# A change to a kernel

A Trainium2 kernel in Tile. Each change is traced through the code before it is run; then its result is given, and at the end why.

## The inputs

From the reference program:

~~~python
D_MODEL = 1024
BATCH = 1
SEQ = 256
DEPTH = 2
N_A_LAYERS = DEPTH // 2
N_B_LAYERS = DEPTH - N_A_LAYERS
EPS = 1e-6
NEG_INF = -1e30
ROPE_THETA = 10000.0
GLA_HEADS = 4
GLA_DK = D_MODEL // (2 * GLA_HEADS)
GLA_DV = D_MODEL // GLA_HEADS
GLA_GATE_RANK = 16
GLA_TAU = 16.0
GLA_CHUNK = 64
GLA_IN = 2 * GLA_HEADS * GLA_DK + 2 * GLA_HEADS * GLA_DV + GLA_GATE_RANK
NSA_HEADS = 16
NSA_KV_HEADS = 4
NSA_GROUP = NSA_HEADS // NSA_KV_HEADS
NSA_HEAD_DIM = D_MODEL // NSA_HEADS
CMP_BLOCK = 32
CMP_STRIDE = 16
CMP_HIDDEN = 4 * NSA_HEAD_DIM
SEL_BLOCK = 64
SEL_TOPK = 16
WINDOW = 512
NSA_QCHUNK = 32
NSA_IN = NSA_HEADS * NSA_HEAD_DIM + 3 * NSA_HEADS
NSA_KV_OUT = 6 * NSA_KV_HEADS * NSA_HEAD_DIM
FORCE_SCORE = 1e4
FFN_DIM = 2816
CONV_WIDTH = 3
gather_blocks = jax.vmap(jax.vmap(lambda blocks, ix: blocks[ix]))
DEPTH_2 = 1
CHUNK = 64
N_META = 16
D_MIX = D_MODEL
M_HEADS = 4
M_HEAD_DIM = (D_MIX // 2) // M_HEADS
M_WIDTH = M_HEADS * M_HEAD_DIM
CONV_W = 4
F_HEADS = 8
def setup_inputs(seed=0):
    out = dict(first_inputs(seed))
    for name, value in second_inputs(seed + 1).items():
        if name != "x":
            out[name + "_2"] = value
    return out
def setup_inputs(seed=0):
    import zlib
    import numpy as np
    out = dict(_drawn_inputs(seed))
    spreads = {}
    factors = {'gla_norm': 3.693,
     'kv_norm': 8.0,
     'cmp_pe_k': 8.0,
     'cmp_pe_v': 6.925,
     'norm_mix_2': 4.118,
     'b_igate_2': 64.0,
     'm_out_norm_2': 21.805,
     'f_q_norm_2': 8.0,
     'f_k_norm_2': 8.0,
     'norm_ffn_2': 22.996}
    for name, (base, spread) in spreads.items():
        noise = np.random.default_rng([zlib.crc32(name.encode()), seed]).standard_normal(out[name].shape)
        drawn = base * np.exp(spread * noise) if base else spread * noise
        out[name] = __import__('jax').numpy.asarray(drawn.astype(out[name].dtype))
    for name, factor in factors.items():
        out[name] = (out[name] * factor).astype(out[name].dtype)
    return out
~~~

## The kernel

This version passes the check below. Parts that the changes do not touch are left out, as marked.

~~~python
from contextlib import ExitStack
import concourse.bass as bass
import concourse.tile as tile
from concourse import mybir
F32 = mybir.dt.float32
F32R = mybir.dt.float32r
BF = mybir.dt.bfloat16
I32 = mybir.dt.int32
U32 = mybir.dt.uint32
AF = mybir.ActivationFunctionType
ALU = mybir.AluOpType
AX = mybir.AxisListType.X
PSUM = bass.MemoryType.PSUM
D = 1024
KT = 8
T = 256
NMETA = 16
L2 = T + NMETA
FF = 2816
NF = FF // 128
EPS = 1e-6
NEG = -1e30
class Pack:
    def __init__(self):
        self.parts, self.at, self.n = [], {}, 0
    def add(self, name, a):
        import numpy as np
        a = np.asarray(a, dtype=np.float32).reshape(128, -1)
        self.at[name] = (self.n, self.n + a.shape[1])
        self.n += a.shape[1]
        self.parts.append(a)
    def array(self):
        import numpy as np
        return np.ascontiguousarray(np.concatenate(self.parts, axis=1))
GAINS = ("mix0", "gla", "ffn0", "kv", "mix1", "ffn1", "fin", "mix2", "ffn2")
GLA_LEVELS = (64, 32, 16, 8, 4, 2, 1)
MASKED = (16, 8, 4, 2, 1)
def prep(inp):
# ... lines 39 to 41 left out
    def cols(v):
        return v.reshape(-1, 128).T
    def wunits(w):
        k, f = w.shape
        return np.ascontiguousarray(w.reshape(k // 128, 128, f // 128, 128).transpose(2, 1, 0, 3)).reshape(f // 128, 128, k)
    def tunits(w):
        k, f = w.shape
        return np.ascontiguousarray(w.reshape(k // 256, 2, 128, f // 512, 512).transpose(3, 0, 2, 1, 4)).reshape(f // 512 * (k // 256), 128, 1024)
    A = {}
# ... lines 51 to 64 left out
    PG = Pack()
# ... lines 66 to 83 left out
    PN = Pack()
# ... lines 85 to 87 left out
    PN.add("cos", np.tile(np.cos(ang), (4, 1)))
    PN.add("sin", np.tile(np.sin(ang), (4, 1)))
# ... lines 90 to 119 left out
    PM = Pack()
# ... lines 121 to 142 left out
class Net:
    RAW, SPL = 4, 4
    TT = ((0, 128), (128, 128))
    TM = ((0, NMETA), (NMETA, 128), (NMETA + 128, 128))
    def __init__(self, tc, A, at, stack):
# ... lines 148 to 156 left out
        self.pp = stack.enter_context(tc.tile_pool(name="ps", bufs=8, space=PSUM))
# ... lines 158 to 163 left out
    def pool(self, name, stack=None, side=None):
        return (stack or self.es).enter_context(self.tc.tile_pool(name=name, bufs=1, side=side, reuse_waits="tile"))
    def t(self, pool, shape, dt=F32, tag=None, bufs=None):
        self.k += 1
        kw = {}
        if tag:
            kw["tag"] = tag
        if bufs:
            kw["bufs"] = bufs
        return pool.tile(shape, dt, name=f"{tag or 'v'}_{self.k}", **kw)
    def ps(self):
        self.k += 1
        return self.pp.tile([128, 512], F32, name=f"ps_{self.k}", tag="ps")
    def consts(self, name, pool):
        n = self.A[name].shape[1]
        t = self.t(pool, [128, n])
        self.nc.scalar.dma_start(t, self.A[name])
        self.ctiles[name] = t
    def cc(self, what, src="c0"):
        a, b = self.at[src][what]
        return self.ctiles[src][:, a:b]
    def tick(self, n=1):
        for _ in range(n):
            while self.bg:
                try:
                    next(self.bg[0])
                    break
                except StopIteration:
                    self.bg.pop(0)
    def drain(self):
        while self.bg:
            self.tick()
    def unit(self, ap):
        nc = self.nc
        raw = self.t(self.wp, [128, 1024], F32, tag="raw", bufs=self.RAW)
        nc.sync.dma_start(raw, ap)
        hi = self.t(self.wp, [128, 1024], F32R, tag="whi", bufs=self.SPL)
        nc.scalar.activation(hi, raw, AF.Copy)
        lo = self.t(self.wp, [128, 1024], F32R, tag="wlo", bufs=self.SPL)
        nc.vector.tensor_sub(lo, raw, hi.bitcast(F32))
        return hi, lo
    def split(self, hi, lo, src):
        self.nc.scalar.activation(hi, src, AF.Copy)
        self.nc.vector.tensor_sub(lo, src, hi.bitcast(F32))
    def mm3(self, o, lh, ll, rh, rl, first, last):
        nc = self.nc
        nc.tensor.matmul(o, lh, rh, start=first, stop=False)
        nc.tensor.matmul(o, lh, rl, start=False, stop=False)
        nc.tensor.matmul(o, ll, rh, start=False, stop=last)
    def unit_w(self, ap, xh, xl, n, o):
        hi, lo = self.unit(ap)
        for k in range(KT):
            s = slice(k * 128, (k + 1) * 128)
            self.mm3(o, hi[:, s], lo[:, s], xh[:, k, :n], xl[:, k, :n], k == 0, k == KT - 1)
    def gemm_w(self, units, xh, xl, n, evac, per=1, ticks=1):
        p = None
        for i in range(units.shape[0]):
            if i % per == 0:
                p = self.ps()
            self.unit_w(units[i], xh, xl, n, p[:, (i % per) * n:(i % per) * n + n])
            self.tick(ticks)
            if i % per == per - 1:
                evac(i // per, p)
# ... lines 227 to 239 left out
    def root(self, pool, v, n, scale):
        r = self.t(pool, [128, n])
        self.nc.gpsimd.tensor_scalar(r, v, scale, EPS, op0=ALU.mult, op1=ALU.add)
        self.nc.gpsimd.tensor_tensor(r, r, self.neg[:, :n], op=ALU.pow)
        return r
# ... lines 245 to 258 left out
    def open_right(self, gains, extra=()):
        self.right = ExitStack()
        self.rp = self.pool(f"right{self.k}", self.right, "right")
        self.gains = {}
        for g in gains:
            t = self.gains[g] = self.t(self.rp, [128, D])
            i = GAINS.index(g)
            self.nc.scalar.dma_start(t, self.A["gains"][i:i + 1].to_broadcast([128, D]))
    def close_right(self):
        self.right.close()
    def xt(self, pool=None, n=T, tag="xt"):
        return [self.t(pool or self.ap, [128, KT, n], F32R, tag=tag + c, bufs=1) for c in "hl"]
    def turn_half(self, xn, hi, lo, k, at):
        p = self.ps()
        for j in range(4):
            self.nc.tensor.transpose(p[:, j * 128:(j + 1) * 128], xn[:, j * 128:(j + 1) * 128], self.ident)
        src = p.rearrange("p (k t) -> p k t", k=4)
        self.split(hi[:, k:k + 4, at:at + 128], lo[:, k:k + 4, at:at + 128], src)
    class Norm:
        def __init__(self, net, x, dests, at=0):
            self.n, self.x, self.dests, self.at = net, x, dests, at
            self.src = x
            self.ss = net.t(net.rp, [128, 4])
            self.xn = {}
        def half(self, t, g):
            return self.x[:, t, g * 512:(g + 1) * 512]
        def square(self, ss, t, g, x):
            sq = self.n.t(self.n.rp, [128, 512], BF, tag="sq", bufs=1)
            self.n.nc.vector.scalar_tensor_tensor(sq, x, 1.0 / D, x, op0=ALU.mult, op1=ALU.mult, accum_out=ss[:, 2 * t + g:2 * t + g + 1])
        def stat(self, t, g):
            self.square(self.ss, t, g, self.half(t, g))
        def pow(self, v):
            r = self.n.t(self.n.rp, [128, 1], tag="nr", bufs=4)
            self.n.nc.gpsimd.tensor_tensor(r, v, self.n.neg[:, 0:1], op=ALU.pow)
            return r
        def root(self, t):
            v = self.n.t(self.n.rp, [128, 1], tag="nv", bufs=4)
            self.n.nc.gpsimd.tensor_scalar(v, self.ss[:, 2 * t:2 * t + 1], self.ss[:, 2 * t + 1:2 * t + 2], EPS, op0=ALU.add, op1=ALU.add)
            return self.pow(v)
        def scale(self, t, i):
            for g in range(2):
                c = slice(g * 512, (g + 1) * 512)
                xn = self.xn[t, g, i] = self.n.t(self.n.rp, [128, 512], tag="xn", bufs=3)
                self.n.nc.vector.scalar_tensor_tensor(xn, self.src[:, t, c], self.rs[t], self.n.gains[self.dests[i][0]][:, c],
                                                      op0=ALU.mult, op1=ALU.mult)
        rs = {}
        def start(self, t):
            self.rs = {**self.rs, t: self.root(t)}
            self.scale(t, 0)
        def turn(self, t, g, i=0):
            _, hi, lo = self.dests[i]
            self.n.turn_half(self.xn[t, g, i], hi, lo, 4 * g, self.at + t * 128)
        def second(self):
            for t in range(2):
                self.scale(t, 1)
                yield
                for g in range(2):
                    self.turn(t, g, 1)
                    yield
    class Norm2(Norm):
        def __init__(self, net, x, dests, at):
            super().__init__(net, x, dests, at)
            self.s2 = net.t(net.rp, [128, 4])
            self.src = net.t(net.rp, [128, 2, D])
        def square(self, ss, t, g, x):
            sq = self.n.t(self.n.rp, [128, 512], BF, tag="sq", bufs=1)
            self.n.nc.scalar.activation(sq, x, AF.Square, scale=1.0 / 32.0, accum_out=ss[:, 2 * t + g:2 * t + g + 1])
        def stat(self, t, g):
            c = slice(g * 512, (g + 1) * 512)
            self.n.nc.vector.tensor_mul(self.src[:, t, c], self.half(t, g), self.n.gains["fin"][:, c])
            self.square(self.ss, t, g, self.half(t, g))
            self.square(self.s2, t, g, self.src[:, t, c])
        def root(self, t):
            nc = self.n.nc
            r = self.r = super().root(t)
            v = self.n.t(self.n.rp, [128, 1], tag="nv", bufs=4)
            nc.gpsimd.tensor_scalar(v, self.s2[:, 2 * t:2 * t + 1], self.s2[:, 2 * t + 1:2 * t + 2], r, op0=ALU.add, op1=ALU.mult)
            nc.gpsimd.tensor_scalar(v, v, r, EPS, op0=ALU.mult, op1=ALU.add)
            r2 = self.pow(v)
            nc.gpsimd.tensor_mul(r2, r2, r)
            return r2
        def start(self, t):
            super().start(t)
            self.n.nc.scalar.activation(self.x[:, t], self.src[:, t], AF.Copy, scale=self.r)
    def add_half(self, nrm, t, g, p):
        h = nrm.half(t, g)
        self.nc.vector.tensor_add(h, p, h)
        nrm.stat(t, g)
    class Residual:
        def __init__(self, net, units, xh, xl):
            self.n, self.units, self.xh, self.xl = net, units, xh, xl
            self.ps = None
            self.done = 0
        def prod(self, ps, t, u, un):
            hi, lo = un
            for j in range(2):
                k, s = 2 * u + j, slice(512 * j, 512 * j + 512)
                a = slice(t * 128, t * 128 + 128)
                self.n.mm3(ps[t], self.xh[:, k, a], self.xl[:, k, a], hi[:, s], lo[:, s], k == 0, k == KT - 1)
        def step(self):
            if not self.ps:
                self.ps = [self.n.ps() for _ in range(2)]
            un = self.n.unit(self.units[self.done])
            for t in range(2):
                self.prod(self.ps, t, self.done, un)
            self.done += 1
        def finish(self, nrm, fill=None):
            n = self.n
            while self.done < 4:
                self.step()
                n.tick()
            for t in range(2):
# ... lines 371 to 391 left out
        def prod(i):
            a = slice(tt[i][0], tt[i][0] + 128)
            for u in range(4):
                for j in range(2):
                    k, s = 2 * u + j, slice(512 * j, 512 * j + 512)
                    self.mm3(ps[i], xh[:, k, a], xl[:, k, a], un[u][0][:, s], un[u][1][:, s], k == 0, k == KT - 1)
        for i in range(len(tt) - 1):
            prod(i)
        def rest():
            prod(len(tt) - 1)
            return ps
# ... lines 403 to 419 left out
    def gla(self):
        nc = self.nc
        with ExitStack() as es:
# ... lines 423 to 439 left out
            E = {}
# ... lines 441 to 443 left out
            def view(a, m):
                return a.rearrange("p (n u m) -> p n u m", u=2, m=m)
# ... lines 446 to 465 left out
            def decay(m):
                n = 512 // m
                e = E[m] = self.t(sp, [128, 1024])
                ev, bv = view(e, m), view(bf, m)
                r = bv[:, :, 0, m - 1:m].to_broadcast([128, n, m])
                nc.vector.tensor_sub(ev[:, :, 0], r, bv[:, :, 0])
                nc.vector.tensor_sub(ev[:, :, 1], bv[:, :, 1], r)
                nc.scalar.activation(e, e, AF.Exp, scale=1.0 / 16.0)
            def evac_a(i, p):
                if i == 0:
                    nc.vector.tensor_copy(aT, p[:16, :T])
                    self.bg.append(decays())
                    return
                w, h = divmod(i - 1, 4)
                if w == 0:
                    nc.scalar.activation(qk[:, 0, h], p[:, :T], AF.Copy)
                else:
                    nc.scalar.activation(qk[:, 1, h], p[:, :T], AF.Copy, scale=128.0 ** -0.5)
# ... lines 484 to 562 left out
            def evac_b(g, ps):
                for t in range(2):
                    s = slice((g % 2) * 512, (g % 2) * 512 + 512)
                    if g < 2:
                        nc.scalar.activation(v[:, t, s], ps[t], AF.Copy)
                    else:
                        nc.scalar.activation(rg[:, t, s], ps[t], AF.Silu)
# ... lines 570 to 577 left out
    def ffn(self, l, after, lead):
        nc = self.nc
        with ExitStack() as es:
# ... lines 581 to 603 left out
            def prod(f, t, g):
                hi, lo = un[f]
                s, w = slice(t * 128, t * 128 + 128), slice(512 * g, 512 * g + 512)
                self.mm3(ps[t][g], gh[:, f, s], gl[:, f, s], hi[:, w], lo[:, w], f == 0, f == NF - 1)
            un = {}
            LAST = 4
# ... lines 610 to 641 left out
    def load_w1(self, i):
        if i < 8:
            n, i = "kv"[i // 4], i % 4
            w = self.w1[n, i] = self.t(self.rp, [128, 4, 256])
            self.nc.sync.dma_start(w, self.A[f"cw1{n}"][:, 4 * i:4 * i + 4])
    def before_nsa(self):
        self.open_right(["kv", "mix1"])
        self.consts("cn", self.kp)
        self.kh, self.kl = self.xt(self.rp, tag="kt")
        self.w1 = {}
        return lambda: self.Norm(self, self.x, [("kv", self.kh, self.kl), ("mix1", self.xh, self.xl)])
    def nsa(self):
        nc = self.nc
        cn = lambda n: self.cc(n, "cn")
        with ExitStack() as es:
# ... lines 657 to 672 left out
            gt = self.t(sp, [128, 2, 48])
            pcT = self.t(sp, [128, 2, T])
            mm = lambda o, l, rr, first=False, last=False: nc.tensor.matmul(o, l, rr, start=first, stop=last, skip_group_check=True)
            def rope(dst, raw):
                p = self.ps()
                nc.tensor.matmul(p, cn("rot"), raw.rearrange("p j t -> p (j t)"), start=True, stop=True)
                u = self.t(sp, [128, 2, T], tag="rp", bufs=1)
                nc.vector.tensor_mul(u, p.rearrange("p (j t) -> p j t", j=2), cn("sin")[:, None, :].to_broadcast([128, 2, T]))
                nc.gpsimd.tensor_mul(dst, raw, cn("cos")[:, None, :].to_broadcast([128, 2, T]))
                nc.vector.tensor_add(dst, dst, u)
            def rope_later(*a):
                yield
                rope(*a)
                yield
            xs = {}
            def spread(n, raw):
                yield
                xx = xs[n] = [self.t(sp, [128, 520]) for i in range(2)]
                nc.gpsimd.memset(xx[1][:, 512:], 0.0)
                for e in range(2):
                    p = self.ps()
                    nc.tensor.matmul(p, cn(f"dup{e}"), raw.rearrange("p j t -> p (j t)"), start=True, stop=True)
                    src = p.rearrange("p (j b s u) -> p j b s u", j=2, b=16, u=2)
                    for par in range(2):
                        r = slice(64 * par, 64 * par + 64)
                        for i in range(2):
                            nc.vector.tensor_add(xx[i][:, :512].rearrange("p (j e b s) -> p j e b s", j=2, e=2, s=8)[r, :, e],
                                                 src[r, :, :, :, par],
                                                 cn(f"pe{n}")[r, 8 * i:8 * i + 8][:, None, None, :].to_broadcast([64, 2, 16, 8]))
                yield
            def compress(n):
                xx = xs[n]
                ph = self.ps()
                for jj in range(16):
                    src = xx[jj // 8].rearrange("p (n s) -> p n s", s=8)[:, jj // 8:jj // 8 + 64, jj % 8]
                    for u in range(2):
                        mm(ph[:, u * 64:(u + 1) * 64], w1[n, jj // 4][:, jj % 4, u * 128:(u + 1) * 128], src, jj == u == 0, jj == 15)
                    if jj % 4 == 3:
                        yield
                gT = self.t(sp, [128, 2, 64], tag="geT", bufs=1)
                nc.scalar.activation(gT.rearrange("p u n -> p (u n)"), ph[:, :128], AF.Gelu_apprx_tanh)
                yield
                p = self.ps()
                if n == "k":
                    for u in range(2):
                        nc.tensor.matmul(p[:, :64], cn("w2k")[:, u * 128:(u + 1) * 128], gT[:, u], start=u == 0, stop=u == 1)
                    for par in range(2):
                        r = slice(64 * par, 64 * par + 64)
                        nc.vector.tensor_copy(kc[r, :, par, :15], p[r, :64].rearrange("p (j u n) -> p j u n", j=2, u=2)[:, :, par, :15])
                    yield
                    return
                for h in range(4):
                    for u in range(2):
                        nc.tensor.matmul(p[:15, h * 64:(h + 1) * 64], gT[:, u, h * 16:h * 16 + 15], cn("w2v")[:, u * 64:(u + 1) * 64],
                                         start=u == 0, stop=u == 1)
                nc.vector.tensor_copy(vc[:15], p[:15, :256])
                yield
                p = self.ps()
                nc.tensor.matmul(p[:, :256], cn("rep")[:16], vc, start=True, stop=True)
                for j in range(2):
                    nc.vector.tensor_mul(vblk[:, 4 * j:4 * j + 4],
                                         p[:, j * 128:(j + 1) * 128].rearrange("p (u d) -> p u d", u=2)[:, None].to_broadcast([128, 4, 2, 64]),
                                         cn("blk").rearrange("p (g u) -> p g u", u=2)[:, :, :, None].to_broadcast([128, 4, 2, 64]))
                yield
            def evac_kv(i, p):
                raw = self.t(sp, [128, 2, T], tag="kraw", bufs=2)
                nc.scalar.activation(raw.rearrange("p j t -> p (j t)"), p, AF.Copy)
                self.bg.insert(0, spread("kv"[i], raw) if i < 2 else rope_later(kT[:, i - 2], raw))
                if i < 2:
                    self.bg.append(compress("kv"[i]))
            ps = self.rest()
            for t in range(2):
                nc.scalar.activation(vs[:, t], ps[t], AF.Copy)
            sec = self.nrm.second()
            self.bg.append(sec)
            self.gemm_w(self.A["kv_a"], kh, kl, T, evac_kv, per=2, ticks=2)
            for _ in sec:
                pass
            p = self.ps()
            self.unit_w(self.A["nsa_q"][0], xh, xl, T, p[:, :T])
            def gates(p):
                e = self.t(sp, [48, T])
                nc.scalar.activation(e, p[:48, :T], AF.Exp, scale=-1.0)
                yield
                p = self.ps()
                for t in range(2):
                    nc.tensor.transpose(p[:, t * 48:(t + 1) * 48], e[:, t * 128:(t + 1) * 128], self.ident[:48, :48])
                gf = gt.rearrange("p t c -> p (t c)")
                nc.vector.tensor_scalar(gf, p[:, :96], 1.0, None, op0=ALU.add)
                nc.vector.reciprocal(gf, gf)
                yield
            self.bg.append(gates(p))
            def comp(j):
                pc = [self.ps() for _ in range(2)]
                ct = self.t(sp, [128, T], tag="ct", bufs=1)
                for i in range(2):
                    for g in range(2):
                        f = 2 * i + g
                        nc.tensor.matmul(pc[i][32 * f:32 * f + 32, :T], kc[:, j].rearrange("p u n -> p (u n)"), qT[:, 4 * j + f],
                                         start=True, stop=True, tile_position=(0, 32 * f))
                    a = slice(64 * i, 64 * i + 64)
                    nc.scalar.activation(ct[a], pc[i][a, :T], AF.Copy)
                yield
                p = self.ps()
                for t in range(2):
                    nc.tensor.transpose(p[:, t * 128:(t + 1) * 128], ct[:, t * 128:(t + 1) * 128], self.ident)
                sc = self.t(sp, [128, 2, 8, 16], tag="csc", bufs=1)
                full = [128, 2, 8, 16]
                m = self.t(sp, [128, 16], tag="cm", bufs=1)
                flat = sc.rearrange("p t h n -> p (t h) n")
                mk = lambda n: cn(n).rearrange("p (t n) -> p t n", t=2)[:, :, None].to_broadcast(full)
                mb = m[:, :, None].to_broadcast([128, 16, 16])
                nc.vector.tensor_add(sc, p[:, :256].rearrange("p (t h n) -> p t h n", t=2, h=8), mk("cmask"))
                nc.vector.tensor_reduce(m, flat, axis=AX, op=ALU.max)
                nc.vector.tensor_sub(flat, flat, mb)
                nc.scalar.activation(sc, sc, AF.Exp)
                yield
                nc.vector.tensor_mul(sc, sc, mk("cones"))
                nc.vector.tensor_reduce(m, flat, axis=AX, op=ALU.add)
                nc.vector.tensor_scalar(m, m, 1e-30, None, op0=ALU.max)
                nc.vector.reciprocal(m, m)
                m3 = m.rearrange("p (t h) -> p t h", t=2)
                nc.vector.tensor_mul(m3, m3, gt[:, :, 8 * j:8 * j + 8])
                nc.vector.tensor_mul(flat, flat, mb)
                yield
                p = self.ps()
                for t in range(2):
                    nc.tensor.transpose(p[:, t * 128:(t + 1) * 128], sc[:, t].rearrange("p h n -> p (h n)"), self.ident)
                nc.scalar.activation(pcT[:, j], p[:, :T], AF.Copy)
                yield
            S, SC, PT, PO, P0 = {}, {}, {}, {}, {}
            def scores(h):
                f, par = divmod(h, 2)
                j = f // 4
                r = slice(64 * par, 64 * par + 64)
                b1, b0 = self.ps(), self.ps()
                for br in range(2):
                    mm(b1[:, br * 256:(br + 1) * 256], qr[r, f, 128:], kT[r, br, j], br == 0)
                mm(b1.rearrange("p (u k) -> p u k", u=2)[:, :, 128:], bid, bcm[:, None, :].to_broadcast([128, 2, 128]), last=True)
                for br in range(2):
                    mm(b0[:, br * 128:(br + 1) * 128], qr[r, f, :128], kT[r, br, j, :128], br == 0)
                mm(b0[:, :256], bid, bcm[:, None, :].to_broadcast([128, 2, 128]), last=True)
                m = self.t(s2, [128, 2, 2], tag="sm", bufs=3)
                if par == 0:
                    SC[f] = self.t(s2, [128, 2, 2, 2], tag="ssum", bufs=3)
                s = SC[f]
                pr = {}
                for t, b, n in ((1, b1, 256), (0, b0, 128)):
                    bv = b[:, :2 * n].rearrange("p (u k) -> p u k", u=2)
                    nc.vector.tensor_reduce(m[:, t], bv, axis=AX, op=ALU.max)
                    nc.vector.tensor_scalar(m[:, t], m[:, t], -1.0, None, op0=ALU.mult)
                    q = pr[t] = self.t(s2, [128, 2, n], tag=f"p{t}", bufs=3)
                    for br in range(2):
                        nc.scalar.activation(q[:, br], bv[:, br], AF.Exp, bias=m[:, t, br:br + 1], accum_out=s[:, t, br, par:par + 1])
                S[h] = pr
                if par:
                    nc.vector.reciprocal(s, s)
                    nc.vector.tensor_mul(s, s, gt[:, :, 16:48].rearrange("p t (b f h) -> p t b f h", b=2, h=2)[:, :, :, f])
            def turned(h):
                f, par = divmod(h, 2)
                pr = S.pop(h)
                p1 = self.ps()
                for c in range(2):
                    for br in range(2):
                        nc.tensor.transpose(p1[:, (2 * c + br) * 128:(2 * c + br + 1) * 128], pr[1][:, br, c * 128:(c + 1) * 128], self.ident)
                if par == 0:
                    P0[f] = self.ps()
                p0 = P0[f]
                for br in range(2):
                    nc.tensor.transpose(p0[:, (2 * par + br) * 128:(2 * par + br + 1) * 128], pr[0][:, br], self.ident)
                t1 = PT[h] = self.t(s2, [128, 2, 2, 128], tag="pt1", bufs=3)
                nc.scalar.activation(t1.rearrange("p c u k -> p (c u k)"), p1, AF.Copy)
                if par:
                    t0 = PT[f, 0] = self.t(s2, [128, 2, 2, 128], tag="pt0", bufs=2)
                    nc.vector.tensor_copy(t0.rearrange("p h u k -> p (h u k)"), p0)
            def values(f):
                j = f // 4
                po = self.ps().rearrange("p (t u h d) -> p t u h d", t=2, u=2, h=2)
                t0 = PT.pop((f, 0))
                for par in range(2):
                    t1 = PT.pop(2 * f + par)
                    hk = 2 * j + par
                    for br in range(2):
                        c = slice(br * 256 + hk * 64, br * 256 + hk * 64 + 64)
                        mm(po[:, 1, br, par], t1[:, 0, br], vs[:, 0, c], par == br == 0)
                        mm(po[:, 1, br, par], t1[:, 1, br], vs[:, 1, c])
                        mm(po[:, 0, br, par], t0[:, par, br], vs[:, 0, c], last=True)
                u = self.t(s2, [128, 2, 2, 2, 64], tag="ou", bufs=2)
                fl = lambda a: a.rearrange("p t u h d -> p (t u h) d")
                nc.vector.tensor_mul(fl(u), fl(po), SC.pop(f).rearrange("p t u h -> p (t u h)")[:, :, None].to_broadcast([128, 8, 64]))
                o = PO[f] = self.t(s2, [128, 2, 128], tag="os", bufs=2)
                nc.gpsimd.tensor_add(o.rearrange("p t (h d) -> p t h d", h=2), u[:, :, 0], u[:, :, 1])
            def outs(f):
                o = PO.pop(f)
                p = self.ps()[:, :T]
                mm(p, vblk[:, f].rearrange("p u d -> p (u d)"), pcT[:, f // 4], True)
                for t in range(2):
                    mm(p[:, t * 128:(t + 1) * 128], o[:, t], self.ident, last=True)
                self.split(oh[:, f], ol[:, f], p)
            def heads():
                LA = 1
                for h in range(16 + 2 * LA + 3):
                    if h < 16:
                        scores(h)
                        yield
                    i = h - LA
                    if 0 <= i < 16:
                        turned(i)
                    i = h - LA - 2
                    if 0 <= i < 16 and i % 2 == 0:
                        values(i // 2)
                    i = h - LA - 4
                    if 0 <= i < 16 and i % 2 == 0:
                        outs(i // 2)
                    yield
            qu = self.A["nsa_q"][1:]
            qp = {}
            def query(f):
                i, j = divmod(f, 2)
                if j == 0:
                    qp[i] = self.ps()
                self.unit_w(qu[f], xh, xl, T, qp[i][:, j * T:(j + 1) * T])
                if j:
                    q = qT[:, 2 * i:2 * i + 2]
                    nc.scalar.activation(q.rearrange("p j t -> p (j t)"), qp.pop(i), AF.Copy, scale=0.125)
            def ropes(i):
                rope(qr[:, 2 * i:2 * i + 2], qT[:, 2 * i:2 * i + 2])
            for f in range(4):
                query(f)
                self.tick()
                if f == 2:
                    ropes(0)
            self.drain()
            self.close_right()
            self.open_right(["ffn1"])
            s2 = self.pool("nsa2", es)
            oh, ol = self.xt(s2)
            res = self.Residual(self, self.A["nsa_o"], oh, ol)
            c0, c1 = comp(0), comp(1)
            self.bg += [c0, c1]
            hg = heads()
            step = lambda: next(hg, None)
            query(4)
            ropes(1)
            self.tick()
            step()
            step()
            query(5)
            self.tick()
            step()
            step()
            self.tick()
            query(6)
            ropes(2)
            self.tick()
            step()
            step()
            query(7)
            self.tick()
            step()
            step()
            ropes(3)
            for h in range(4, 16):
                self.tick()
                step()
                step()
                if h in (8, 12, 15):
                    res.step()
            for _ in hg:
                pass
            nrm = self.Norm(self, self.x, [("ffn1", self.xh, self.xl)])
            res.finish(nrm)
    def before_mix2(self):
        nc = self.nc
        self.open_right(["fin", "mix2"])
        meta = self.t(self.rp, [NMETA, D])
        nc.scalar.dma_start(meta, self.A["meta"])
        def make():
            ss = self.t(self.rp, [NMETA, 1])
            sq = self.t(self.rp, [NMETA, D])
            nc.scalar.activation(sq, meta, AF.Square, accum_out=ss)
            r = self.rstd(self.rp, ss, 1, 1.0 / D)
            nc.vector.scalar_tensor_tensor(sq, meta, r, self.gains["mix2"][:NMETA], op0=ALU.mult, op1=ALU.mult)
            p = self.ps()
            for k in range(KT):
                nc.tensor.transpose(p[:, k * NMETA:(k + 1) * NMETA], sq[:, k * 128:(k + 1) * 128], self.ident[:NMETA, :NMETA])
            self.split(self.xh[:, :, :NMETA], self.xl[:, :, :NMETA], p[:, :KT * NMETA].rearrange("p (k t) -> p k t", k=KT))
            return self.Norm2(self, self.x, [("mix2", self.xh, self.xl)], NMETA)
        return make
    def mix2(self):
        nc = self.nc
        cm = lambda n: self.cc(n, "cm")
        with ExitStack() as es:
            sp = self.pool("mix2", es)
            self.consts("cm", sp)
            bcm = self.t(sp, [128, 128], BF)
            bid = self.t(sp, [128, 128], BF)
            nc.gpsimd.tensor_copy(bcm, cm("causal"))
            nc.gpsimd.tensor_copy(bid, self.ident)
            sel = self.t(sp, [128, 12], F32R)
            nc.vector.tensor_copy(sel, cm("sel"))
            gqk = self.t(sp, [128, 1])
            nc.vector.scalar_tensor_tensor(gqk, cm("g_q"), 0.125, cm("g_k"), op0=ALU.mult, op1=ALU.mult)
            xh, xl = self.xh, self.xl
            TM = self.TM
            G = self.t(sp, [128, L2])
            Gh = self.t(sp, [128, L2], F32R)
            Gl = self.t(sp, [128, L2], F32R)
            gT = self.t(sp, [128, 3, 128])
            ones = self.t(sp, [128, L2])
            nc.gpsimd.memset(ones, 1.0)
            fkT = self.t(sp, [128, 4, L2])
            fqT = self.t(sp, [128, 4, T])
            fv = self.t(sp, [128, 3, 512])
            mT = self.t(sp, [128, 8, L2])
            mv = self.t(sp, [128, 3, 4, 129])
            so = self.t(sp, [128, 2, 512])
            nc.gpsimd.memset(mv[:, :, :, 128:129], 1.0)
            yh, yl = self.xt(sp)
            E = [self.t(sp, [128, 4, T]) for _ in range(3)]
            STEPS = ((NMETA, 0), (128, 0), (128, 128))
            def gates(p):
                zb = self.t(sp, [128, L2])
                e = self.t(sp, [128, L2])
                nc.scalar.activation(zb, p[:, :L2], AF.Identity, bias=cm("bias"))
                nc.scalar.activation(e, zb, AF.Abs)
                nc.scalar.activation(e, e, AF.Exp, scale=-1.0)
                nc.scalar.activation(e, e, AF.Ln, bias=1.0)
                nc.vector.scalar_tensor_tensor(e, zb, 0.0, e, op0=ALU.min, op1=ALU.subtract)
                nc.vector.tensor_tensor_scan(G, ones, e, 0.0, op0=ALU.mult, op1=ALU.add)
                b0 = self.t(sp, [4, L2])
                nc.vector.tensor_copy(b0, G[32:36])
                nc.vector.tensor_sub(G[0:4], zb[0:4], b0)
                nc.vector.tensor_tensor_scan(b0, ones[0:4], G[0:4], 0.0, op0=ALU.mult, op1=ALU.max)
                nc.vector.tensor_copy(G[96:100], b0)
                self.split(Gh, Gl, G)
                for _ in range(4):
                    yield
                p = self.ps()
                for i, (a, n) in enumerate(TM):
                    nc.tensor.transpose(p[:n, i * 128:(i + 1) * 128], G[:, a:a + n], self.ident)
                nc.vector.tensor_copy(gT[:, 1:], p[:, 128:384].rearrange("p (i c) -> p i c", i=2))
                nc.vector.tensor_copy(gT[:NMETA, 0], p[:NMETA, 0:128])
                yield
                for h2 in range(2):
                    p = self.ps()
                    for j in range(2):
                        h = 2 * h2 + j
                        sl = sel[:, 8 + h:9 + h].to_broadcast([128, 128])
                        o = p[:, j * T:(j + 1) * T]
                        nc.tensor.matmul(o, sl, Gh[:, NMETA:], start=True, stop=False)
                        nc.tensor.matmul(o, sl, Gl[:, NMETA:], start=False, stop=True)
                        for i, (rows, c0) in enumerate(STEPS):
                            nc.vector.tensor_scalar(E[i][:rows, h, c0:], o[:rows, c0:], gT[:rows, i, h:h + 1], 0.0,
                                                    op0=ALU.subtract, op1=ALU.max)
                    yield
            def weights():
                for i, (rows, c0) in enumerate(STEPS):
                    e = E[i][:rows, :, c0:]
                    nc.scalar.activation(e, e, AF.Exp, scale=-1.0)
                    if i:
                        d = E[i][:, :, c0:c0 + 128]
                        nc.gpsimd.tensor_mul(d, d, cm("upper")[:, None, :].to_broadcast([128, 4, 128]))
                yield
                for h in range(4):
                    p, pm = self.ps(), self.ps()
                    q = mT[:, h, NMETA:]
                    nc.tensor.matmul(pm[:NMETA, :T], mT[:, 4 + h, :NMETA], q, start=True, stop=True)
                    nc.tensor.matmul(p[:, :T], mT[:, 4 + h, NMETA:NMETA + 128], q, start=True, stop=True)
                    nc.tensor.matmul(p[:, T:T + 128], mT[:, 4 + h, NMETA + 128:], q[:, 128:], start=True, stop=True)
                    for (rows, c0), e, src in zip(STEPS, E, (pm[:NMETA, :T], p[:, :T], p[:, T:T + 128])):
                        e = e[:rows, h, c0:]
                        nc.vector.scalar_tensor_tensor(e, src, 128.0 ** -0.5, e, op0=ALU.mult, op1=ALU.mult)
                    yield
            cq = cm("cqk").rearrange("p (f j) -> p f j", j=4)
            def evac_w(i, p):
                if i == 0:
                    self.bg.append(gates(p))
                    return
                i -= 1
                w = cq[:, i]
                o = self.t(sp, [128, L2], tag="cv", bufs=2)
                s = p[:, :L2]
                nc.scalar.activation(o, s, AF.Copy, scale=w[:, 3:4])
                for j in (2, 1, 0):
                    d = 3 - j
                    nc.vector.scalar_tensor_tensor(o[:, d:], s[:, :L2 - d], w[:, j:j + 1], o[:, d:], op0=ALU.mult, op1=ALU.add)
                nc.scalar.activation(mT[:, i], o, AF.Silu)
            def head_norm(ps, tt, dst, gain):
                n = len(tt)
                ss = self.t(sp, [128, n, 8])
                for i, p in enumerate(ps):
                    sq = self.t(sp, [128, 512], tag="fsq", bufs=2)
                    nc.scalar.activation(sq, p, AF.Square)
                    nc.vector.tensor_reduce(ss[:, i], sq.rearrange("p (h d) -> p h d", h=8), axis=AX, op=ALU.add)
                r = self.rstd(sp, ss.rearrange("p i h -> p (i h)"), 8 * n, 1.0 / 64)
                fs = []
                for i, p in enumerate(ps):
                    f = self.t(sp, [128, 8, 64], tag="fn", bufs=3)
                    nc.vector.tensor_mul(f, p.rearrange("p (h d) -> p h d", h=8),
                                         r[:, 8 * i:8 * i + 8][:, :, None].to_broadcast([128, 8, 64]))
                    fs.append(f)
                yield
                o = 0
                for f, (a, m) in zip(fs, tt):
                    q = self.ps()
                    for j in range(4):
                        nc.tensor.transpose(q[:, j * 128:j * 128 + m], f[:m, 2 * j:2 * j + 2].rearrange("p h d -> p (h d)"),
                                            self.ident[:m, :m])
                    src = q.rearrange("p (j t) -> p j t", j=4)[:, :, :m]
                    if gain is None:
                        nc.scalar.activation(dst[:, :, o:o + m], src, AF.Copy)
                    else:
                        nc.scalar.activation(dst[:, :, o:o + m], src, AF.Copy, scale=gain)
                    o += m
                yield
            mm = lambda o, l, rr, first=False, last=False: nc.tensor.matmul(o, l, rr, start=first, stop=last, skip_group_check=True)
            FP, FT, FO = {}, {}, {}
            def fox(h):
                f, par = divmod(h, 2)
                r = slice(64 * par, 64 * par + 64)
                b = self.ps()
                o1, o0 = b[:, :L2], b[:, L2:L2 + 144]
                mm(o1, fqT[r, f, 128:], fkT[r, f], True)
                mm(o0, fqT[r, f, :128], fkT[r, f, :144])
                sl = sel[:, h:h + 1].to_broadcast([128, 128])
                for gg in (Gh, Gl):
                    mm(o1, sl, gg)
                    mm(o0, sl, gg[:, :144])
                mm(o1[:, 144:], bid, bcm)
                mm(o0[:, 16:], bid, bcm, last=True)
                m = self.t(sp, [128, 2], tag="fm", bufs=3)
                s = self.t(sp, [128, 2], tag="fs", bufs=3)
                nc.vector.tensor_reduce(m[:, 1:], o1, axis=AX, op=ALU.max)
                nc.vector.tensor_reduce(m[:, :1], o0, axis=AX, op=ALU.max)
                nc.vector.tensor_scalar(m, m, -1.0, None, op0=ALU.mult)
                pp = self.t(sp, [128, 416], tag="fp", bufs=3)
                for t, (u, w) in enumerate(((L2, 144), (0, L2))):
                    nc.scalar.activation(pp[:, u:u + w], b[:, u:u + w], AF.Exp, bias=m[:, t:t + 1], accum_out=s[:, t:t + 1])
                nc.vector.reciprocal(s, s)
                for t, (u, w) in enumerate(((L2, 144), (0, L2))):
                    nc.vector.tensor_scalar(pp[:, u:u + w], pp[:, u:u + w], s[:, t:t + 1], None, op0=ALU.mult)
                FP[h] = pp
            def fox_t(h):
                pp = FP.pop(h)
                q, q2 = self.ps(), self.ps()
                nc.tensor.transpose(q2[:NMETA, 0:128], pp[:, L2:L2 + 16], self.ident)
                nc.tensor.transpose(q2[:NMETA, 128:256], pp[:, 0:16], self.ident)
                nc.tensor.transpose(q[:, 0:128], pp[:, L2 + 16:], self.ident)
                nc.tensor.transpose(q[:, 128:256], pp[:, 16:144], self.ident)
                nc.tensor.transpose(q[:, 256:384], pp[:, 144:L2], self.ident)
                pt = self.t(sp, [128, 384], tag="fpt", bufs=3)
                pm = self.t(sp, [NMETA, 256], tag="fpm", bufs=3)
                nc.scalar.activation(pt, q[:, :384], AF.Copy)
                nc.vector.tensor_copy(pm, q2[:NMETA, :256])
                FT[h] = pt, pm
            def fox_v(h):
                f, par = divmod(h, 2)
                pt, pm = FT.pop(h)
                if par == 0:
                    FO[f] = self.ps()
                po = FO[f]
                r = slice(64 * par, 64 * par + 64)
                c = slice(64 * h, 64 * h + 64)
                mm(po[r, :T], fv[:, 1, c], pt[:, :256], True)
                mm(po[r, 128:T], fv[:, 2, c], pt[:, 256:])
                mm(po[r, :T], fv[:NMETA, 0, c], pm, last=True)
                if par == 1:
                    self.split(yh[:, 4 + f], yl[:, 4 + f], FO.pop(f)[:, :T])
            def foxes():
                for h in range(10):
                    if h < 8:
                        fox(h)
                    if 2 <= h:
                        fox_v(h - 2)
                    if 1 <= h < 9:
                        fox_t(h - 1)
                    yield
# ... lines 1151 to 1195 left out
            def evac_fv(g, ps):
                for i in range(3):
                    nc.scalar.activation(fv[:, i], ps[i], AF.Copy)
            def evac_mv(g, ps):
                for i in range(3):
                    nc.scalar.activation(mv[:, i, :, :128], ps[i].rearrange("p (h d) -> p h d", h=4), AF.Copy)
            def evac_mo(g, ps):
                for i in range(2):
                    nc.scalar.activation(so[:, i], ps[i], AF.Exp, scale=-1.0)
                    nc.vector.tensor_scalar(so[:, i], so[:, i], 1.0, None, op0=ALU.add)
                    nc.vector.reciprocal(so[:, i], so[:, i])
# ... lines 1207 to 1218 left out
            self.open_right(["ffn2"])
            res = self.Residual(self, self.A["m_o"], yh, yl)
            fx = foxes()
            for i, _ in enumerate(fx):
                self.tick()
                if i in (2, 5, 7, 9):
                    res.step()
            self.drain()
            nrm = self.Norm(self, self.x, [("ffn2", self.xh, self.xl)])
            res.finish(nrm)
    def peer(self, out):
        nc = self.nc
        NB = 16
        x, xh, xl = self.x, self.xh, self.xl
        with ExitStack() as es:
# ... lines 1234 to 1240 left out
            H = {}
            def hq(q):
                if q not in H:
                    H[q] = self.t(hb if q == 2 else hp, [128, 32, T], tag="H", bufs=1 if q == 2 else 2)
                return H[q]
            def u_pair(c):
                p = self.ps()
                for j in range(2):
                    self.unit_w(self.A["p_u"][2 * c + j], xh, xl, T, p[:, j * T:(j + 1) * T])
                    self.tick()
                q, i = divmod(2 * c, 32)
                nc.scalar.activation(hq(q)[:, i:i + 2].rearrange("p i t -> p (i t)"), p, AF.Gelu)
            ys = {}
            VL = 4
            def v_prod(c, un, w, t, g):
                s, d = slice(t * 128, t * 128 + 128), slice(512 * g, 512 * g + 512)
                self.mm3(ys[t, g], w[0][:, s], w[1][:, s], un[0][:, d], un[1][:, d], c == 0, c == 127)
            def v_load(c, bufs=2):
                un = self.unit(self.A["p_v"][c])
                if not ys:
                    for t in range(2):
                        for g in range(2):
                            ys[t, g] = self.ps()
                w = [self.t(sp, [128, T], F32R, tag="W" + k, bufs=VL) for k in "hl"]
                self.split(*w, H[c // 32][:, c % 32])
                return un, w
            def v_chunk(c):
                un, w = v_load(c)
                for t in range(2):
                    for g in range(2):
                        v_prod(c, un, w, t, g)
            def gates_batch(half, b, op):
# ... lines 1273 to 1276 left out
                B = self.t(op, [128, 128, NB], BF, tag="B", bufs=1)
# ... lines 1278 to 1305 left out
                def top16(v, ix, src, n):
                    nc.vector.max(v[:, 0:8], src)
                    nc.vector.max_index(ix[:, 0:8], v[:, 0:8], src)
                    rest = self.t(kp, [128, n], tag=f"rest{n}", bufs=2)
                    nc.vector.match_replace(rest, v[:, 0:8], src, -3.0e38)
                    nc.vector.max(v[:, 8:16], rest)
                    nc.vector.max_index(ix[:, 8:16], v[:, 8:16], rest)
# ... lines 1313 to 1407 left out
            def phase(fs, half=None):
                n = len(fs)
                bb = list(range(T // NB)) if half is not None else []
                for i, f in enumerate(fs):
                    f()
                    while bb and len(bb) > (T // NB) * (n - 3 - i) / (n - 2):
                        gates_batch(half, bb.pop(0), op)
            U = lambda a, b: [lambda c=c: u_pair(c) for c in range(a, b)]
            V = lambda a, b: [lambda c=c: v_chunk(c) for c in range(a, b)]
# ... lines 1417 to 1431 left out
def tile_network(tc, A, at, out):
    with ExitStack() as es:
        n = Net(tc, A, at, es)
        n.begin()
        n.gla()
        with ExitStack() as es2:
            n.kp = n.pool("nsac", es2)
            n.ffn(0, n.before_nsa, lambda: n.lead(A["kv_b"], n.kh, n.kl, n.TT))
            n.nsa()
        n.ffn(1, n.before_mix2, lambda: n.lead(A["m_t"], n.xh, n.xl, n.TM))
        n.mix2()
        n.peer(out)
def kernel(**inputs):
# ... lines 1445 to 1450 left out
    A = {k[3:]: nc.dram_tensor(k, v.shape, mybir.dt.from_np(v.dtype), kind="ExternalInput").ap() for k, v in arrays.items()}
    out = nc.dram_tensor("out_x", (T, D), F32, kind="ExternalOutput").ap()
# ... lines 1453 to 1457 left out
~~~

## The check

Each version is built for the chip and then run in the instruction-level simulator with its race detector on. The run must end, and the outputs must be finite and agree with the reference within bounds. A version can fail by a data race, a semaphore race, a deadlock, NaN or inf, wrong values, a read of memory that it has not written, or a refusal by the build. The simulator fills memory that was never written with NaN and refuses most reads of bytes that still belong to an earlier tile. Tile gives a tile its slot at its first write; tiles of one tag take their slots in the order in which the code first writes them, while other ready work may be reordered; a deadlock over slots is found when the kernel is built. The race detector takes semaphore waits and drains, with what follows from them, as order. Queue order serves between TensorE's matmuls and transposes, except in the row-tile case below; on another engine it does not order a compute instruction's write after an earlier compute instruction's read, whatever the distance. It also counts as data races, when nothing orders them, two engines on one PSUM bank and 32-partition quadrant, reads included; two matmuls from different row tiles of one tiling mode into one bank and quadrant; and two Pool instructions in which different Q7 cores both read or both write the same 16 partitions, the cores being counted from each operand's start partition. A wait on an engine's compute instruction covers its earlier compute instructions. Most reads of SBUF or PSUM bytes last written under another tensor's name are refused, padding included.

## Change 1, to the kernel above

~~~diff
--- before.py
+++ after.py
@@ -870,7 +870,7 @@
                     mm(p[:, t * 128:(t + 1) * 128], o[:, t], self.ident, last=True)
                 self.split(oh[:, f], ol[:, f], p)
             def heads():
-                LA = 1
+                LA = 2
                 for h in range(16 + 2 * LA + 3):
                     if h < 16:
                         scores(h)
@@ -936,7 +936,7 @@
                 self.tick()
                 step()
                 step()
-                if h in (8, 12, 15):
+                if h in (9, 13, 15):
                     res.step()
             for _ in hg:
                 pass
~~~

### Trace

1. Hunk 1: `LA = 1` becomes `LA = 2` in `heads()`. This moves `turned`, `values` and `outs` relative to `scores`, and lengthens the range from 21 to 23 trips. It touches tags `p0`, `p1`, `sm`, `ssum`, `pt0`, `pt1`, `ou`, `os`, the PSUM tag `ps`, and the time at which `oh`, `ol` columns are written. Hunk 2: the `res.step()` trips go from `(8, 12, 15)` to `(9, 13, 15)`. This touches the two `Residual` PSUM tiles, the weight units, and the reads of `oh`, `ol`. No shape changes.

2. Range and indices. `range(16 + 2 * LA + 3)` is 0..22. `turned(h-2)` covers 0..15 at h = 2..17. `values((h-4)//2)` runs at h = 4, 6, .., 18, and `outs((h-6)//2)` at h = 6, 8, .., 20. All eight pairs are visited, and every `pop` finds its key: `values(f)` at h = 2f+4 follows `turned(2f+1)` at h = 2f+3.

3. Do three slots of `p0` and `p1` hold the longer lead? At trip h, `scores(h)` writes before `turned(h-2)` reads, so h-2, h-1 and h are live: three tiles, three slots. The next first write comes after `turned(h-2)`. This closes with no slack. `sm` is read only inside its own `scores`.

4. `ssum`: `SC[f]` is first written at h = 2f and last read by `values(f)` at h = 2f+4. `scores(2f+4)` on that trip creates `SC[f+2]` first, so f, f+1 and f+2 are live: three slots of three. For f = 0 these are SC[0], SC[1] and SC[2] at h = 4; SC[3] comes at h = 6, after the release.

5. `pt1`: at h = 2f+4, `turned(2f+2)` joins PT[2f] and PT[2f+1], three of three. `pt0`: the pair's tile is made at h = 2f+3 and read at 2f+4, within two. `os`: at h = 2f+6, `values(f+1)` precedes `outs(f)`, so two of two. `ou` is consumed inside `values`.

6. PSUM, eight slots: `P0[f]` spans h = 2f+2 to 2f+3, with `scores` (two banks) between its halves. Add two for `Residual`, or one for an open `qp`, and a transient `p1`; `comp` holds two only within one segment. The early mix of `qp`, `P0`, `comp` and `scores` stays below eight. No cycle appears.

7. Inputs of `scores`: pairs of `step()` still run h = 0 after `ropes(1)`, 1 after `query(5)`, 2 after `ropes(2)`, and 3 after `query(7)`; the loop begins at h = 4. `ropes(3)` precedes it. The ticks of `comp` do not move, and `outs` now reads `pcT` later, so those orders hold.

8. Alignment of the generator with the loop. For h < 16 a trip has two yields: the first `step()` runs `scores(h)`, the second runs `turned`, `values` and `outs`. Four pairs precede the loop, so loop trip h finishes generator trip h exactly.

9. Are the columns of `oh` ready at each `res.step()`? `prod` reads `self.xh[:, k, a]` with `k = 2 * u + j`. Step u = 0 reads columns 0 and 1. `outs(1)` runs at h = 8, and the step is at 9: written. Step u = 1 reads columns 2 and 3. `outs(3)` runs at h = 12, and the step is at 13: written.

10. Step u = 2 reads columns 4 and 5, and is still at h = 15. `outs(4)` runs at h = 14. For column 5, `i = h - LA - 4` must be 10, which is h = 16. At h = 15 it is 9, which is odd, so nothing runs. Trip 16 lies in `for _ in hg: pass`, after the loop. With the old lead, i was 10 at h = 15 and `outs(5)` came just before the step.

11. Can Tile order the late write before this read? Dependencies follow the order in which instructions are traced, so the matmul over `oh[:, 5]` precedes the `split` into `oh[:, 5]`, which becomes a write after read. `oh, ol = self.xt(s2)` makes new tiles, and only `self.split(oh[:, f], ol[:, f], p)` in `outs` writes them in the printed lines. Column 5 therefore has no bytes written under that name when TensorE reads it, in both hi and lo.

12. The slot counts are tight but close. The step at h = 15 reads `oh[:, 5]` and `ol[:, 5]` before their first write, on every schedule. The simulator should meet unwritten bytes or another tile's bytes there, before any output value is compared. The forecast is an invalid read at the third residual step.

Verdict before the run: it reads memory that it has not written, or goes out of bounds (chance of passing: 3 in 100).

### Result

The version read memory that it had not written, or went out of bounds.

~~~text
RuntimeError: Attempt to read data for sbuf tensor xth_629_4011 (id: 524) accessed memory that's potentially conflicting with
  - v_80_492 (line 173, 
~~~

## Trying a fix

Steps 10 and 11 found it: xth_629_4011 fits oh, the xth tile read by the third res.step(), over bytes of v_80_492; the message is cut after line 173. The trip 15 in hunk 2 is the fault; that step has to follow trip 16.

~~~diff
--- before.py
+++ after.py
@@ -937,8 +937,9 @@
                 step()
                 step()
-                if h in (9, 13, 15):
+                if h in (9, 13):
                     res.step()
-            for _ in hg:
-                pass
+            for i, _ in enumerate(hg):
+                if i == 0:
+                    res.step()
             nrm = self.Norm(self, self.x, [("ffn1", self.xh, self.xl)])
             res.finish(nrm)
~~~

The first pass of the tail loop ends generator trip 16, where outs(5) writes column 5 of oh and ol, so the third step finds columns 4 and 5 written. Columns 6 and 7 come at trips 18 and 20, before res.finish. LA stays 2, and the two residual banks are already open. The remaining risk is a tight slot order or a second fault hidden by the invalid read; it looks small. Chance of passing: 92 in 100.

The patched version passed the check.

The run confirms the cause and builds with `LA = 2` and the same buffer counts; the patched version was not run on a chip. The patch cures the fault: `enumerate(hg)` places the third product after `outs(5)`. It gives up having that product traced before trip 16; trips 17 to 22 still come after it. By the code, dropping 15 alone would also do (not run), since `res.finish` comes after the tail loop and runs steps while `self.done < 4`. The moves to 9 and 13 were not tested alone.

## Why change 1 failed

By the check, most reads of memory not written, or of bytes that still belong to an earlier tile, fail the version; Tile keeps the order in which the code traces write and read. In the kernel before the change, `LA = 1` put `outs(5)` inside loop trip 15, before the step. A chip would be harmed (not run): by the code, the matmuls multiply leftover bytes, and a wait cannot mend an order traced backwards.

The trace in hindsight. The forecast was right, by the right cause. Step 10 decided it, and step 11 added that nothing else printed writes the tile. Recounted, the trips of `turned`, `values` and `outs`, the three live tiles of `p0`, `p1`, `ssum` and `pt1`, and columns 0 to 3 at trips 9 and 13 all hold. Step 6 rested on a sum that it did not fully form. The result settles the doubt left in step 12: the bytes belonged to another tile. The patched version passed with the same `LA = 2` and the same buffer counts, so the tight slots and the PSUM use also build.

To carry over. When a pipeline lead inside a generator changes, recompute for every consumer outside it which trip makes the last of the writes that it reads, and check that this trip is traced before the read.
